# A change to a kernel

A Trainium2 kernel in raw Bass. Each change is traced through the code before it is run; then its result is given, and at the end why.

## The inputs

From the reference program:

~~~python
D_MODEL = 1024
BATCH = 1
SEQ = 512
DEPTH = 1
MOBA_HEADS = 8
MOBA_HEAD_DIM = 64
MOBA_BLOCK = 256
MOBA_TOPK = 3
MOBA_Q_CHUNK = 32
GLA_HEADS = 4
GLA_DK = D_MODEL // 2 // GLA_HEADS
GLA_DV = D_MODEL // GLA_HEADS
GLA_GATE_RANK = 16
GLA_GATE_TAU = 16.0
GLA_CHUNK = 64
T5_BUCKETS = 32
T5_MAX_DIST = 128
D_FF = 4 * D_MODEL
EPS = 1e-6
MOBA_WIDTH = MOBA_HEADS * MOBA_HEAD_DIM
GLA_K_WIDTH = GLA_HEADS * GLA_DK
GLA_V_WIDTH = GLA_HEADS * GLA_DV
IN_SPLIT_SIZES = (MOBA_WIDTH, MOBA_WIDTH, MOBA_WIDTH,
                  GLA_K_WIDTH, GLA_K_WIDTH, GLA_V_WIDTH, GLA_GATE_RANK, GLA_V_WIDTH,
                  D_MODEL, D_MODEL)
IN_SPLIT_POINTS = tuple(sum(IN_SPLIT_SIZES[:i + 1]) for i in range(len(IN_SPLIT_SIZES) - 1))
D_IN = sum(IN_SPLIT_SIZES)
DEPTH_2 = 2
FOX_HEADS = 8
FOX_HEAD_DIM = 64
FOX_WIDTH = FOX_HEADS * FOX_HEAD_DIM
RET_HEADS = 4
RET_HEAD_DIM = 128
RET_WIDTH = RET_HEADS * RET_HEAD_DIM
MIX_WIDTH = FOX_WIDTH + RET_WIDTH
D_FF_2 = 4 * D_MODEL
def setup_inputs(seed=0):
    out = dict(first_inputs(seed))
    for name, value in second_inputs(seed + 1).items():
        if name != "x":
            out[name + "_2"] = value
    return out
def setup_inputs(seed=0):
    import zlib
    import numpy as np
    out = dict(_drawn_inputs(seed))
    spreads = {}
    factors = {'moba_q_norm_g': 8.0,
     'moba_k_norm_g': 8.0,
     'gla_gate_bias': 3.581,
     'gla_out_norm_g': 3.25,
     'ret_gn_g_2': 8.0}
    for name, (base, spread) in spreads.items():
        noise = np.random.default_rng([zlib.crc32(name.encode()), seed]).standard_normal(out[name].shape)
        drawn = base * np.exp(spread * noise) if base else spread * noise
        out[name] = jnp.asarray(drawn.astype(out[name].dtype))
    for name, factor in factors.items():
        out[name] = (out[name] * factor).astype(out[name].dtype)
    return out
~~~

## The kernel

This version passes the check below. Parts that the changes do not touch are left out, as marked.

~~~python
from contextlib import ExitStack
import numpy as np
import concourse.bass as bass
from concourse import mybir
F32 = mybir.dt.float32
F32R = mybir.dt.float32r
BF16 = mybir.dt.bfloat16
U32 = mybir.dt.uint32
ALU = mybir.AluOpType
ACT = mybir.ActivationFunctionType
AX = mybir.AxisListType
KB = 1024
S = 512
NEG = -1.0e30
C_ID, C_BLK, C_GM, C_CM, C_COS, C_SIN, C_DEC, C_OH, C_END = 0, 128, 256, 384, 512, 1024, 1536, 3584, 4224
V_G1, V_G2, V_MQ, V_MK, V_GB, V_GO, V_LN1G, V_LN1B, V_LN2G, V_LN2B, V_RG, V_BF, V_T5, V_END = (
    0, 8, 16, 17, 18, 22, 24, 40, 56, 72, 88, 96, 98, 106)
def constants():
    c = np.zeros((128, C_END), np.float32)
# ... lines 20 to 26 stand in the diff
    c[:, C_COS:C_COS + S] = np.cos(ang)
    c[:, C_SIN:C_SIN + S] = np.sin(ang) * np.where(p < 64, 1.0, -1.0)[:, None]
    d = (np.arange(S)[None, :] - p[:, None]).astype(np.float64)
    for h in range(4):
        lg = np.log(1.0 - 2.0 ** (-5.0 - h))
        c[:, C_DEC + S * h:C_DEC + S * h + S] = np.where(d >= 0, np.exp(lg * np.maximum(d, 0)), 0.0)
    dist = 511 - np.arange(639)
    large = 16 + (np.log(np.maximum(dist, 1) / 16.0) / np.log(8.0) * 16).astype(np.int64)
    bucket = np.where(dist < 16, np.maximum(dist, 0), np.minimum(large, 31))
    row = np.where(dist < 0, 32, bucket)
    c[row, C_OH + np.arange(639)] = 1.0
    return c
def flat(ws):
    out = []
    for w in ws:
        if w is None:
            continue
        if isinstance(w, list):
            out += flat(w)
        else:
            out.append(w)
    return out
class Sem:
    def __init__(self, handle):
        self.h, self.n = handle, 0
class Queue:
    def __init__(self, sem):
        self.sem, self.ops, self.seen = sem, [], {}
    def op(self, fn, *waits, sem=None, inc=1, signal=True):
        need = {}
        for s, v in flat(waits):
            if v > self.seen.get(s, 0):
                need[s] = max(need.get(s, 0), v)
        self.seen.update(need)
        s = (sem or self.sem) if signal else None
        if s:
            s.n += inc
        self.ops.append((list(need.items()), fn, s, inc))
        return (s, s.n) if s else None
# ... lines 66 to 72 left out
def build(nc, xT, w_in, gate_up, w_bm, w_bg, w_out, w_up, w_down, w_in2, w_out2, w_ff1, w_ff2,
          consts, params, out, vrev, cneg):
    ctx = ExitStack()
    with ctx:
        base = -(-nc.sbuf_base // 64) * 64
        def at(name, off_kb, shape, dt=F32):
            return nc.alloc_sbuf_tensor_at(name, shape, dt, offset=base + int(off_kb * KB))
        def sem(name):
            return Sem(ctx.enter_context(nc.semaphore(name)))
        PE, V, A, G, SP = (Queue(sem(n)) for n in ("s_pe", "s_dve", "s_act", "s_pool", "s_sp"))
# ... lines 83 to 93 left out
        g0 = 112
# ... lines 95 to 97 left out
        onev = at("onev", g0 + 2, [128, 128])
        prm = at("prm", g0 + 2.5, [128, V_END])
# ... lines 100 to 104 left out
        tB = at("tB", g0 + 7, [128, S])
        accq = at("accq", g0 + 9, [128, S])
        g0 -= 1
        H = at("H", g0 + 12, [128, 8, S])
        ident, blk = cst[:, 0:128], cst[:, 128:256]
# ... lines 110 to 112 left out
        banks = [ctx.enter_context(nc.psum_tensor(f"ps{i}", [128, 512], F32)) for i in range(8)]
        free = [None] * 8
# ... lines 115 to 117 left out
        def slab(src, k0, k1, c0, c1, kind):
            v = src.rearrange("(k p) c -> p k c", p=128)[:, k0:k1, c0:c1]
            nk, ncol = k1 - k0, c1 - c0
            cuts = {"T": [(0, nk, j, min(j + 128, ncol)) for j in range(0, ncol, 128)],
# ... lines 122 to 127 left out
        def pair_cols(src, j):
            v = src.rearrange("(k p) c -> p k c", p=128)
# ... lines 130 to 133 left out
        def cols(src, c0, c1, k0=0, k1=8):
            for c in range(c0, c1, 256):
                slab(src, k0, k1, c, min(c + 256, c1), "T")
        def values(src, c0, c1):
            for c in range(c0, c1, 512):
                for k in (0, 4):
                    slab(src, k, k + 4, c, c + 512, "V")
# ... lines 141 to 180 left out
        def load_slab():
# ... lines 182 to 185 left out
            for part, (v, nk, ncol, o) in enumerate(slabs[n]):
                if n == 0 and part:
                    t_x.append(load_x(0))
# ... lines 189 to 206 left out
        def prepare():
# ... lines 208 to 212 left out
            n, part, (k0, k1, c0, c1), last = pieces[i]
            _, nk, ncol, o = slabs[n][part]
            src = stage[n % 2][:, o:o + nk * ncol].rearrange("p (k c) -> p k c", k=nk)[:, k0:k1, c0:c1]
# ... lines 216 to 222 left out
            t_hi = A.op(lambda e: e.activation(hi, src, ACT.Copy), st_landed[n, part], w_free[u], sem=s_whi)
            t_lo = V.op(lambda e: e.tensor_tensor(lo, src, hi.bitcast(F32), ALU.subtract),
# ... lines 225 to 228 left out
            if last:
# ... lines 230 to 242 left out
        def product(o, w, k, c, x, kx, first, last, *waits, tok=slice(0, S), t_x=None):
            hi, lo, t_hi, t_lo = w
            PE.op(lambda e: e.matmul(o, hi[:, k, c], x.hi[:, kx, tok], start=first, stop=False),
                  t_hi, t_x or x.t[kx], list(waits), signal=False)
            PE.op(lambda e: e.matmul(o, hi[:, k, c], x.lo[:, kx, tok], start=False, stop=False), signal=False)
            return PE.op(lambda e: e.matmul(o, lo[:, k, c], x.hi[:, kx, tok], start=False, stop=last),
                         t_lo, sem=s_wpe, signal=last)
# ... lines 250 to 253 left out
        def gemm(x, nk, evac, more=0):
            i, w = piece(more=more)
            width = w[0].shape[2]
            for c0 in range(0, width, 128):
# ... lines 258 to 260 left out
                for k in range(nk):
                    t = product(o, w, k, slice(c0, c0 + m), x, k, k == 0, k == nk - 1, free[b] if k == 0 else None)
# ... lines 263 to 266 left out
        def gemm_thin(x, dst, wait):
            i, (w, _, t_hi, t_lo) = piece()
            n, b = w.shape[2], next_bank()
            m = n - 32
            for k in range(8):
                for v in (x.hi, x.lo):
                    last = k == 7 and v is x.lo
                    t = PE.op(lambda e, k=k, v=v, last=last: e.matmul(
                        banks[b][0:n, :], w[:, k, :], v[:, k, :], start=(k == 0 and v is x.hi), stop=last),
                        t_hi, t_lo, x.t[k], free[b] if k == 0 else None, sem=s_wpe, signal=last)
# ... lines 277 to 280 left out
            free[b] = V.op(lambda e: e.tensor_tensor(dst, dst, banks[b][0:m, :], ALU.add), t)
            return free[b]
        def gemm_pair(x, evac0, evac1, order=range(8), between=None):
            two = [(piece(), next_bank()) for _ in range(2)]
            for n, k in enumerate(order):
                for (i, w), b in two:
                    t = product(banks[b][:, :], w, k, slice(0, 128), x, k, n == 0, n == 7, free[b] if n == 0 else None)
# ... lines 288 to 296 left out
        def gemm_tok(x, evac):
            first = state["bank"]
            for q in range(4):
                i, (hi, lo, t_hi, t_lo) = piece()
                for n in range(4):
                    b = (first + n) % 4
                    for k in range(2):
                        kk = 2 * q + k
                        sl = slice(128 * n, 128 * n + 128)
# ... lines 306 to 319 left out
        background, pace = [], [0.0, 0.0]
# ... lines 321 to 330 left out
        def tick():
# ... lines 332 to 336 left out
            pace[1] += pace[0]
            while pace[1] >= 1.0:
                pace[1] -= 1.0
                step_background()
        def later(*what):
            for f in what:
                for _ in range(3):
                    yield
                f()
        def spaced(what, n):
            for f in what:
                for _ in range(n):
                    yield
# ... lines 350 to 353 left out
        def split(x, k, src, t_src, sc=None, after=None):
            hi, lo = x.hi[:, k, :], x.lo[:, k, :]
            if sc is None:
                t1 = A.op(lambda e: e.activation(hi, src, ACT.Copy), t_src, x.free, after)
                t2 = V.op(lambda e: e.tensor_tensor(lo, src, hi.bitcast(F32), ALU.subtract), t1, t_src, x.free, after)
            else:
                t1 = A.op(lambda e: e.activation(hi, src, ACT.Copy, scale=sc), t_src, x.free, after)
                t2 = V.op(lambda e: e.scalar_tensor_tensor(out=lo, in0=src, scalar=sc, in1=hi.bitcast(F32),
                                                           op0=ALU.mult, op1=ALU.subtract), t1, t_src, x.free, after)
            x.t[k] = [t1, t2]
            return [t1, t2]
# ... lines 365 to 369 left out
        t_prm = A.op(lambda e: e.dma_start(prm[:, :], params), sem=s_c[4], inc=16)
        t_x = []
        load_slab()
        t_x += [load_x(k) for k in (1, 2, 3)]
# ... lines 374 to 376 left out
        c3 = V.op(lambda e: e.memset(onev[:, :], 1.0 / 256))
# ... lines 378 to 384 left out
        gup = at("gup", g0 + 92, [16, 512])
        t_gup = A.op(lambda e: e.dma_start(gup[:, :], gate_up), sem=s_c[7], inc=16)
# ... lines 387 to 389 left out
        sq = [at("sq0", g0 + 80, [128, S]), at("sq1", g0 + 82, [128, S])]
        sq_free, rb_free = [None, None], [None]
        lhs = at("t5col", g0 + 72, [33, 128])
        t5 = bass.AP(tensor=prm[:, :].tensor, offset=V_T5, ap=[[V_END, 33], [1, 8], [0, 16]])
        t_l = V.op(lambda e: e.tensor_copy(lhs[:, :].rearrange("p (h c) -> p h c", h=8), t5), t_prm)
        t_acc = None
        for k in range(8):
            split(P, k, H[:, k, :], [t_x[k // 2], t_prm], prm[:, V_G1 + k:V_G1 + k + 1])
            if k == 0:
                prepare()
            t_s = A.op(lambda e, k=k: e.activation(sq[k % 2][:, :], H[:, k, :], ACT.Square), t_x[k // 2], sq_free[k % 2])
            if k == 0:
                t_acc = V.op(lambda e: e.tensor_copy(accq[:, :], sq[0][:, :]), t_s, done(PE))
            else:
                t_acc = V.op(lambda e, k=k: e.tensor_tensor(accq[:, :], accq[:, :], sq[k % 2][:, :], ALU.add),
                             t_s, t_acc)
            sq_free[k % 2] = t_acc
        t_xread = [t_s, t_acc, P.t[7]]
        t_maskf = V.op(lambda e: e.tensor_copy(maskf[:, :], cm2[:, 128:256]), t_cm2)
        c8 = V.op(lambda e: e.tensor_copy(gmask[:, :], cm2[:, 0:128]), t_cm2)
        c9 = V.op(lambda e: e.tensor_scalar(mqs, prm[:, V_MQ:V_MQ + 1], 0.125, None, ALU.mult), t_prm)
        t_const = [c9, t_prm, t_cst]
        def rms_scale(t_acc, rb_use=None):
            t_m = PE.op(lambda e: e.matmul(banks[4][:, :], onec[:, :], accq[:, :], start=True, stop=True),
                        t_acc, free[4], t_const)
            t = A.op(lambda e: e.activation(tB[:, :], banks[4][:, :], ACT.Ln, bias=epsc), t_m, rb_free[0], t_const)
            free[4] = t
            t = A.op(lambda e: e.activation(rB[:, :], tB[:, :], ACT.Exp, scale=-0.5), t, rb_use)
# ... lines 418 to 420 left out
        def first_scale():
# ... lines 422 to 425 left out
            t = A.op(lambda e: e.activation(rcol[:, 4:8], banks[5][:, 0:4], ACT.Ln, bias=epsc), t_m)
            free[5] = t
            t_rtok.append(A.op(lambda e: e.activation(rtok, rcol[:, 4:8], ACT.Exp, scale=-0.5), t))
# ... lines 429 to 438 left out
        gqk = at("gqk", 80, [128, 8, S])
        gv = at("gv", 96, [128, 4, 1024])
        nm, sm, ri = stat[:, 0:32], stat[:, 32:64], stat[:, 64:96]
        def t5_bias():
            rev = at("rev", g0 + 69, [128, 640])
            t = []
            for b, c in ((6, 0), (7, 320)):
                t_m = PE.op(lambda e, b=b, c=c: e.matmul(banks[b][:, 0:320], lhs[:, :], oh[:, c:c + 320], start=True,
                                                         stop=True), t_l, t_oh, free[b])
                t.append(V.op(lambda e, b=b, c=c: e.tensor_copy(rev[:, c:c + 320], banks[b][:, 0:320]), t_m))
                free[b] = t[-1]
            many = bass.AP(tensor=rev[:, :].tensor, offset=0, ap=[[640, 128], [0, 8], [1, 640]])
# ... lines 451 to 453 left out
        def load_E(h, *waits):
            src = bass.AP(tensor=vrev.tensor, offset=vrev.offset + 127 + h * 128 * 640, ap=[[639, 128], [1, S]])
            t_E[h] = G.op(lambda e: e.dma_start(Eb[h % 2][:, :], src), list(waits), sem=s_E[h % 2], inc=16)
        def to_sb(dst, t_r):
            def f(o, t, dst=dst):
                return V.op(lambda e: e.tensor_tensor(dst, o, rB[0:o.shape[0], :], ALU.mult), t, t_r)
            return f
        def hp(h):
            return slice(64 * (h % 2), 64 * (h % 2) + 64)
        s_dup = [[sem(f"s_dup{p}{i}") for i in range(2)] for p in range(2)]
        class Heads:
            def __init__(self, ring):
                self.ring, self.t, self.last_score = ring, {}, {}
            def ready(self, h):
# ... lines 468 to 476 left out
            def queries(self, j, src, t, sc, *waits):
                wait = [self.room(j), list(waits)]
                ts = []
                for h in (2 * j, 2 * j + 1):
                    qs, r, other = self.tiles(h)[0], hp(h), hp(h + 1)
                    hi, x = qs[r, :], src[r, :]
                    t1 = A.op(lambda e, hi=hi, x=x: e.activation(hi, x, ACT.Copy, scale=sc), t, wait)
                    t2 = V.op(lambda e, hi=hi, x=x, qs=qs, other=other: e.scalar_tensor_tensor(
                        out=qs[other, :], in0=x, scalar=sc, in1=hi.bitcast(F32), op0=ALU.mult, op1=ALU.subtract), t1, t)
                    self.t.setdefault(h, []).append([t1, t2])
                    ts += [t1, t2]
                return ts
            def keys(self, j, src, t, *waits):
                wait = [self.room(j), list(waits)]
                ts = []
                for h in (2 * j, 2 * j + 1):
                    _, kh, kl = self.tiles(h)
                    r, other, s = hp(h), hp(h + 1), s_dup[j % 2][h % 2]
                    hi, lo, x = kh[r, :], kl[r, :], src[r, :]
                    t1 = A.op(lambda e, hi=hi, x=x: e.activation(hi, x, ACT.Copy), t, wait)
                    t2 = V.op(lambda e, hi=hi, lo=lo, x=x: e.tensor_tensor(lo, x, hi.bitcast(F32), ALU.subtract), t1, t)
                    G.op(lambda e, hi=hi, kh=kh, other=other: e.dma_start(kh[other, :], hi), t1, wait, sem=s, inc=16)
                    t3 = G.op(lambda e, lo=lo, kl=kl, other=other: e.dma_start(kl[other, :], lo), t2, wait, sem=s, inc=16)
                    self.t.setdefault(h, []).append([t1, t2, t3])
                    ts += [t1, t2]
# ... lines 502 to 507 left out
        def qk_square(heads, m, t_in):
            v, s = val[m % 2], sq[m % 2]
            t = A.op(lambda e: e.activation(s[:, :], v[:, :], ACT.Square), t_in, sq_free[m % 2])
            after_ticks(7, lambda: qk_mean(heads, m, t))
        def qk_mean(heads, m, t):
            s = sq[m % 2]
# ... lines 514 to 516 left out
            t = PE.op(lambda e: e.matmul(banks[b][:, :], blk, s[:, :], start=True, stop=True), t, free[b], t_const)
            sq_free[m % 2] = free[b] = t
            owed.append(lambda: qk_scale(heads, m, t, b))
            after_ticks(2, settle)
        def qk_scale(heads, m, t, b):
            j, v, s = m // 2, val[m % 2], sq[m % 2]
            t = A.op(lambda e: e.activation(tB[:, :], banks[b][:, :], ACT.Ln, bias=epsc), t, rb_free[0])
            free[b] = t
            t = A.op(lambda e: e.activation(s[:, :], tB[:, :], ACT.Exp, scale=-0.5), t)
            rb_free[0] = t
            gain = prm[:, V_MK:V_MK + 1] if m % 2 else mqs
            t = V.op(lambda e: e.scalar_tensor_tensor(out=v[:, :], in0=v[:, :], scalar=gain, in1=s[:, :],
                                                      op0=ALU.mult, op1=ALU.mult), t)
            sq_free[m % 2] = t
# ... lines 531 to 534 left out
        def softmax_heads(heads, vv, t_v, bias_of, finished):
# ... lines 536 to 540 left out
            def scores(n):
# ... lines 542 to 545 left out
                bias, t_b = biases[n]
# ... lines 547 to 553 left out
                t = V.op(lambda e: e.tensor_tensor_reduce(p[:, 0:w], banks[sb][:, 0:w], bias, -1.0, 3.0e38,
                                                          ALU.add, ALU.min, nm[:, c:c + 1]), t, t_b, pS_free[n % len(pS)])
                free[sb] = bias_read[n % 2] = bias_done[n] = t
                t_max[n] = t
            def exponentials(n):
# ... lines 559 to 561 left out
                t_exp[n] = A.op(lambda e: e.activation(p[:, 0:w], p[:, 0:w], ACT.Exp, bias=nm[:, c:c + 1], scale=-1.0,
# ... lines 563 to 566 left out
            def normalise(n):
                if 0 <= n < 32:
                    w, p = 128 * (n % 4 + 1), pS[n % len(pS)]
                    t_norm[n] = A.op(lambda e: e.activation(p[:, 0:w], p[:, 0:w], ACT.Copy, scale=ri[:, n:n + 1]), t_ri[n])
            def turn(n):
# ... lines 572 to 574 left out
                for j in range(i + 1):
                    t2 = PE.op(lambda e, j=j: e.transpose(banks[6][:, 128 * j:128 * j + 128],
                                                          p[:, 128 * j:128 * j + 128], ident), t, free[6])
                pS_free[n % len(pS)] = t2
                hi, lo = (x[:, i:4 * i + 1:3, :] for x in (hi_T, lo_T))
                src = banks[6][:, 0:w].rearrange("p (j q) -> p j q", j=i + 1)
                t = A.op(lambda e: e.activation(hi, src, ACT.Copy), t2, PT_free[0])
                t2 = V.op(lambda e: e.tensor_tensor(lo, src, hi.bitcast(F32), ALU.subtract), t, t2)
                free[6] = [t, t2]
                t_pt.setdefault(h, []).append([t, t2])
            def weigh(h):
                o = banks[7][:, :]
                for j in range(4):
                    for x in (hi_T, lo_T):
                        last = j == 3 and x is lo_T
                        t = PE.op(lambda e, j=j, x=x, last=last: e.matmul(
                            o[:, 128 * j:S], vv[:, j, h, :], x[:, 4 * j:3 * j + 4, :].rearrange("p b c -> p (b c)"),
                            start=(j == 0 and x is hi_T), stop=last), t_pt[h], t_v, free[7], signal=last)
                PT_free[0] = free[7] = t
                def end():
                    free[7] = finished(h, o, t)
                owed.append(end)
            bias_for(0)
            bias_for(1)
            for n in range(-3, 32):
                while not heads.ready((n + 3) // 4):
                    yield
# ... lines 602 to 605 left out
                yield
# ... lines 607 to 613 left out
                yield
            settle()
            yield
            weigh(7)
            yield
            settle()
        def split_values(vv, b, o, t, sc, *waits):
            o8 = o.rearrange("p (h d) -> p h d", h=8)
            hi, lo = vv[:, b, :, 0:64], vv[:, b, :, 64:128]
            t1 = A.op(lambda e: e.activation(hi, o8, ACT.Copy, scale=sc), t, list(waits))
            t2 = V.op(lambda e: e.scalar_tensor_tensor(out=lo, in0=o8, scalar=sc, in1=hi.bitcast(F32),
                                                       op0=ALU.mult, op1=ALU.subtract), t1, t)
            return [t1, t2]
        def both_halves(dst, o, t, *waits):
            t1 = A.op(lambda e: e.activation(dst, o[64:128, :], ACT.Copy), t, list(waits))
            return V.op(lambda e: e.tensor_tensor(dst, o[0:64, :], dst, ALU.add), t1, t)
# ... lines 630 to 634 left out
        def ev_val(m):
            def ev(o, t):
                t1 = V.op(lambda e: e.tensor_tensor(val[m % 2][:, :], o, rB[:, :], ALU.mult),
# ... lines 638 to 655 left out
            return ym_t[h // 2]
        def moba_bias(h, i):
            if i == 1 and 1 <= h < 7:
                load_E(h + 1, bias_done[4 * h - 1])
            return Eb[h % 2][:, 128 * (3 - i):S], t_E[h]
        background.append(softmax_heads(moba, vv, t_mv, moba_bias, moba_done))
        glow = at("glow", g0 + 94, [16, 512])
        t_glow = []
        pace[0] = 0.42
        t_gqk = [None] * 8
        def ev_gqk(j):
            def ev(o, t):
                t_gqk[j] = to_sb(gqk[:, j, :], t_rB)(o, t)
                return t_gqk[j]
            return ev
        for ev in (ev_val(2), ev_val(3), ev_gqk(0), ev_gqk(1), ev_val(4), ev_val(5), ev_gqk(2), ev_gqk(3),
                   ev_gqk(4), ev_val(6), ev_val(7), ev_gqk(5), ev_gqk(6), ev_gqk(7)):
            gemm(P, 8, ev)
        t_gv = []
        for half in range(2):
            def ev_gv(b, o, t, half=half):
                t_gv.append(V.op(lambda e: e.tensor_scalar(gv[:, b, 512 * half:512 * half + 512], o, rtok[:, b:b + 1],
                                                           None, ALU.mult), t, t_rtok))
                return t_gv[-1]
            gemm_tok(P, ev_gv)
        finish_background()
        t = gemm_thin(P, glow[:, :], None)
        t_glow.append(V.op(lambda e: e.tensor_tensor(glow[:, :], glow[:, :], rB[0:16, :], ALU.mult), t, t_rB))
        t_moba = [ym_t, PT_free, pS_free, free[4:8]]
        go = at("go", g0 + 28, [128, 8, S])
        gm = at("gm", g0 + 44, [128, 8, S])
        on = at("on", g0 + 60, [128, 8, S])
        Sst = at("Sst", g0 + 12, [128, 8, 256])
        b16 = at("b16", g0 + 20, [128, S])
        tm1 = at("tm1", g0 + 22, [128, S])
# ... lines 691 to 697 stand in the diff
        tg1 = V.op(lambda e: e.memset(AT[:, :, :], 0.0), t_moba, t_rB, t_rtok)
        t_on = [None] * 4
        def log_sigmoid(z, bias, n, t, w_a, w_b, dst_a, dst_b):
            t1 = A.op(lambda e: e.activation(dst_a, z, ACT.Abs, bias=bias), t, w_a)
            t1 = A.op(lambda e: e.activation(dst_a, dst_a, ACT.Exp, scale=-1.0), t1)
            t1 = A.op(lambda e: e.activation(dst_a, dst_a, ACT.Ln, bias=1.0), t1)
# ... lines 704 to 810 stand in the diff
                t_go[j] = V.op(lambda e: e.tensor_tensor(go[:, j, :], o, rB[:, :], ALU.mult), t, t_rB, t_moba)
                return t_go[j]
            gemm(P, 8, ev)
        for j in range(8):
            def ev(o, t, j=j):
                t_gm[j] = V.op(lambda e: e.tensor_tensor(gm[:, j, :], o, rB[:, :], ALU.mult), t, t_rB, t_moba)
                return t_gm[j]
            gemm(P, 8, ev)
        finish_background()
        t_gg = [None] * 8
        gh = at("gh", g0 + 12, [128, 8, S])
        def gate_output(j):
            s = sq[j % 2]
            t = A.op(lambda e: e.activation(s[:, :], go[:, j, :], ACT.Sigmoid), t_go[j], sq_free[j % 2])
            t = V.op(lambda e: e.tensor_tensor(s[:, :], go[:, j, :], s[:, :], ALU.mult), t)
            t = V.op(lambda e: e.tensor_tensor(go[:, j, :], on[:, j, :], s[:, :], ALU.mult), t, t_on)
            sq_free[j % 2] = t
            t_go[j] = t
        def sigmoid_of(x, j, ts):
            ts[j] = A.op(lambda e: e.activation(x[:, j, :], x[:, j, :], ACT.Sigmoid), ts[j])
        t_gla = done(PE, V, A)
        for j in range(4):
            split(Q, j, ym[:, j, :], [ym_t[j], t_on, t_gla])
        background.append(spaced([lambda j=j: gate_output(j) for j in range(8)], 3))
        background.append(spaced([lambda j=j: sigmoid_of(gm, j, t_gm) for j in range(8)], 3))
        pace[0] = 1.0
        for j in range(8):
            def ev(o, t, j=j):
                t_gg[j] = V.op(lambda e: e.tensor_tensor(gh[:, j, :], o, rB[:, :], ALU.mult), t, t_gla)
                return t_gg[j]
            gemm(P, 8, ev)
        finish_background()
        background.append(spaced([lambda j=j: sigmoid_of(gh, j, t_gg) for j in range(8)], 1))
        background.append(spaced([lambda j=j: split(P, j, go[:, j, :], t_go[j]) for j in range(8)], 2))
        xr = at("xr", g0 + 60, [128, 8, S])
        t_x = SP.op(lambda e: e.dma_start(xr[:, :, :], xv),
                    done(PE, V, A), sem=s_c[10], inc=16)
        jj = [0]
        def ev_bm(o, t):
            j = jj[0]
            jj[0] += 1
            t_gm[j] = V.op(lambda e: e.tensor_tensor(gm[:, j, :], o, gm[:, j, :], ALU.mult), t, t_gm[j])
            return t_gm[j]
        for _ in range(4):
            gemm(Q, 4, ev_bm)
        finish_background()
        for j in range(8):
            def ev(o, t, j=j):
                t1 = V.op(lambda e: e.tensor_tensor(gh[:, j, :], o, gh[:, j, :], ALU.mult), t, t_gg[j])
                t2 = V.op(lambda e: e.tensor_tensor(gh[:, j, :], gh[:, j, :], gm[:, j, :], ALU.add), t1, t_gm[j])
                t_gg[j] = t2
# ... lines 862 to 866 left out
        for j in range(8):
            def ev(o, t, j=j):
                t_h[j] = V.op(lambda e: e.tensor_tensor(H[:, j, :], o, xr[:, j, :], ALU.add), t, t_x, Q.t[j])
                return t_h[j]
            gemm(Q, 8, ev)
            split(P, j, H[:, j, :], t_h[j], prm[:, V_G2 + j:V_G2 + j + 1])
            s = sq[j % 2]
            t_s = A.op(lambda e, j=j, s=s: e.activation(s[:, :], H[:, j, :], ACT.Square), t_h[j], sq_free[j % 2])
            if j == 0:
                t_acc = V.op(lambda e: e.tensor_copy(accq[:, :], sq[0][:, :]), t_s, done(PE))
            else:
                t_acc = V.op(lambda e, s=s: e.tensor_tensor(accq[:, :], accq[:, :], s[:, :], ALU.add), t_s, t_acc)
            sq_free[j % 2] = t_acc
        rl = [at("rl0", g0 + 28, [128, S]), at("rl1", g0 + 30, [128, S])]
        fq2 = [at("f0", g0 + 32, [128, S]), at("f1", g0 + 34, [128, S])]
        def hidden(scale_tok=None):
            t_start = done(PE, V, A)
            rl_free, f_free = [t_start, t_start], [t_start, t_start]
            def up(j, o, t):
# ... lines 886 to 888 left out
                else:
                    t_r = V.op(lambda e: e.scalar_tensor_tensor(out=r[:, :], in0=o, scalar=0.0, in1=rB[:, :],
                                                                op0=ALU.max, op1=ALU.mult),
# ... lines 892 to 897 left out
        def ff(up, first, begun, whole):
            for g in range(4):
                for j in range(begun if g == 0 else 0, 8):
                    gemm(P, 8, lambda o, t, j=j: up(j, o, t))
                for j in range(whole if g == 3 else 8):
                    def ev(o, t, j=j, g=g):
                        if first and g == 0:
                            t_h[j] = V.op(lambda e: e.scalar_tensor_tensor(
                                out=H[:, j, :], in0=H[:, j, :], scalar=first, in1=o, op0=ALU.mult, op1=ALU.add),
                                t, t_h[j])
                        else:
                            t_h[j] = V.op(lambda e: e.tensor_tensor(H[:, j, :], H[:, j, :], o, ALU.add), t, t_h[j])
# ... lines 910 to 913 left out
                    if g == 3:
                        yield j
# ... lines 916 to 920 left out
        for j in (6, 7):
            def ev(o, t, j=j):
                t_h[j] = V.op(lambda e: e.tensor_tensor(H[:, j, :], H[:, j, :], o, ALU.add), t, t_h[j])
# ... lines 924 to 926 left out
        alpha = float(4 ** 0.25)
# ... lines 928 to 932 left out
        halves = (slice(0, 256), slice(256, 512))
        class Norm:
# ... lines 935 to 938 left out
            def tile(self, j):
                if j == 0:
                    self.acc = V.op(lambda e: e.tensor_copy(accq[:, :], H[:, 0, :]), t_h[0], self.start)
                else:
                    self.acc = V.op(lambda e: e.tensor_tensor(accq[:, :], accq[:, :], H[:, j, :], ALU.add),
                                    t_h[j], self.acc)
                if j == 1:
                    background.append(spaced([self.centre], 3))
                    pace[0] = 1.0
                for k in {2: (0,), 3: (1, 2), 4: (3, 4)}.get(j, ()):
                    self.deviate(k, slice(0, S))
            def centre(self):
                t = PE.op(lambda e: e.matmul(banks[4][:, :], onec[:, :], accq[:, :], start=True, stop=True),
                          self.acc, free[4])
                self.t_c = free[4] = A.op(lambda e: e.activation(cB[:, :], banks[4][:, :], ACT.Copy, scale=4.0),
                                          t, self.start)
                self.acc = [self.acc, t]
            def deviate(self, k, sl):
                t = V.op(lambda e: e.tensor_tensor(d8[:, k, sl], H[:, k, sl], cB[:, sl], ALU.subtract),
# ... lines 958 to 962 left out
                s = sq[k % 2]
                t = A.op(lambda e: e.activation(s[:, sl], d8[:, k, sl], ACT.Square), t, sq_free[k % 2])
                self.d[k] = [self.d[k], t]
                self.pending.append((k, sl, s, t))
                if len(self.pending) > 1:
                    self.add()
            def add(self):
                while self.pending:
                    k, sl, s, t = self.pending.pop(0)
                    self.acc2 = V.op(lambda e, sl=sl, s=s: e.tensor_tensor(acc2[:, sl], acc2[:, sl], s[:, sl], ALU.add),
                                     t, self.acc2)
                    sq_free[k % 2] = self.acc2
            def late(self, j, sl):
                self.acc = V.op(lambda e: e.tensor_tensor(accq[:, sl], accq[:, sl], H[:, j, sl], ALU.add),
                                t_h[j], self.acc)
                self.deviate(j, sl)
        class Half:
# ... lines 980 to 982 left out
            def mean(self):
# ... lines 984 to 986 left out
                self.t_m = free[4] = A.op(lambda e: e.activation(muB[:, sl], banks[4][:, sl], ACT.Copy), t, n.start)
                t = V.op(lambda e: e.tensor_tensor(qB[:, sl], muB[:, sl], cB[:, sl], ALU.subtract), self.t_m, n.start)
                self.q = A.op(lambda e: e.activation(qB[:, sl], qB[:, sl], ACT.Square), t)
            def minus(self, *ks):
                sl = self.sl
                for k in ks:
                    self.y[k] = V.op(lambda e, k=k: e.tensor_tensor(d8[:, k, sl], H[:, k, sl], muB[:, sl], ALU.subtract),
                                     self.t_m, t_h[k], self.n.d[k])
            def scale(self):
# ... lines 996 to 998 left out
                t = V.op(lambda e: e.tensor_tensor(qB[:, sl], banks[5][:, sl], qB[:, sl], ALU.subtract), t, self.q)
                free[5] = t
                t = A.op(lambda e: e.activation(tB[:, sl], qB[:, sl], ACT.Ln, bias=eps5), t, rb_free[0])
                self.r = A.op(lambda e: e.activation(rB[:, sl], tB[:, sl], ACT.Exp, scale=-0.5), t, n.start)
            def times(self, *ks):
                sl = self.sl
                for k in ks:
                    t = V.op(lambda e, k=k: e.tensor_tensor(d8[:, k, sl], d8[:, k, sl], rB[:, sl], ALU.mult),
                             self.r, self.y[k])
                    g, b = (prm[:, v + k:v + k + 1] for v in (self.vg, self.vb))
                    self.fin[k] = A.op(lambda e, k=k, g=g, b=b: e.activation(H[:, k, sl], d8[:, k, sl], ACT.Identity,
                                                                             bias=b, scale=g), t)
                    if self.keep:
                        self.sub[k] = A.op(lambda e, k=k: e.activation(P.hi[:, k, sl], H[:, k, sl], ACT.Copy),
                                           self.fin[k], P.free)
            def lows(self, *ks):
                sl = self.sl
                for k in ks if self.keep else ():
                    t = V.op(lambda e, k=k: e.tensor_tensor(P.lo[:, k, sl], H[:, k, sl], P.hi[:, k, sl].bitcast(F32),
                                                            ALU.subtract), self.sub[k])
                    self.sub[k] = [self.sub[k], t]
        def last_three(norm, scale, vg, vb, nxt, out_half=None, last_wide=False):
            tail = [piece(1) for _ in range(3)]
            low = [next_bank() for _ in range(3)]
            high = [next_bank(), 6, 7]
            A_, B_ = (Half(norm, sl, vg, vb, nxt is not None) for sl in halves)
            def part(p, hf, ks, then=True):
                sl, (i, w), b = halves[hf], tail[p], (low, high)[hf][p]
                for k in ks:
                    t = product(banks[b][:, sl], w, k, slice(0, 128), Q, k, k == 0, k == 7, free[b], tok=sl)
# ... lines 1029 to 1031 left out
                if scale:
                    t1 = V.op(lambda e: e.scalar_tensor_tensor(out=H[:, j, sl], in0=H[:, j, sl], scalar=scale,
                                                               in1=banks[b][:, sl], op0=ALU.mult, op1=ALU.add),
                              t, t_h[j])
                else:
                    t1 = V.op(lambda e: e.tensor_tensor(H[:, j, sl], H[:, j, sl], banks[b][:, sl], ALU.add),
# ... lines 1038 to 1051 left out
            norm.add()
# ... lines 1053 to 1056 left out
            A_.scale()
# ... lines 1058 to 1066 left out
            norm.add()
            if nxt:
                two = [(piece(1), next_bank()) for _ in range(3)]
            def head(half, ks):
                for k in ks if nxt else ():
                    for (i, w), b in two:
                        t = product(banks[b][:, half.sl], w, k, slice(0, 128), P, k, k == 0, k == 7, free[b],
                                    tok=half.sl, t_x=half.sub[k])
                        if k == 7 and half is B_:
# ... lines 1076 to 1084 left out
            B_.scale()
# ... lines 1086 to 1109 left out
            sq_free[:] = [norm.acc2, norm.acc2]
            if nxt:
                t = head(B_, range(8))
                for (_, b), ev in zip(two, nxt):
# ... lines 1114 to 1116 left out
        pS = [at(f"x_pS{i}", g0 + 12 + 2 * i, [128, S]) for i in range(2)] + [rB, tB]
# ... lines 1118 to 1135 left out
        parked = bass.AP(tensor=vrev.tensor, offset=vrev.offset, ap=[[S, 128], [128 * S, 8], [1, S]])
        def decay(h):
            return dec[:, h - 1, :] if h else accq[:, :]
        for L in range(2):
            t_ph = done(V, A, PE)
            s_l = [sem(f"s_L{L}_{i}") for i in range(5)]
            s_cb = [sem(f"s_cb{L}_{i}") for i in range(2)]
# ... lines 1143 to 1159 left out
            def ev_fl(o, t, L=L):
                t3, t2 = log_sigmoid(o, prm[0:8, V_BF + L:V_BF + L + 1], 8, t, t_ph, t_ph, lsg, lsb)
# ... lines 1162 to 1183 left out
            def load_cb(h, L=L):
                src = cneg[L][h:h + 1, :]
# ... lines 1186 to 1220 left out
            def ev_r(j):
                def ev(o, t):
                    sc = 1.0 if j < 4 else float(128 ** -0.5)
                    t1 = V.op(lambda e: e.scalar_tensor_tensor(out=rdst(j), in0=o, scalar=sc, in1=tab[:, 0, :],
                                                               op0=ALU.mult, op1=ALU.mult), t, t_tab, t_ph, Q.free)
                    t2 = V.op(lambda e: e.scalar_tensor_tensor(out=rb[0:64, :], in0=o[64:128, :], scalar=sc,
                                                               in1=tab[64:128, 1, :], op0=ALU.mult, op1=ALU.mult),
                              r_free[0])
                    t3 = V.op(lambda e: e.scalar_tensor_tensor(out=rb[64:128, :], in0=o[0:64, :], scalar=sc,
# ... lines 1230 to 1263 left out
            def retention():
                it_free, norm = t_fox, iter(())
                for h in range(4):
# ... lines 1267 to 1288 left out
                    t_o = A.op(lambda e, h=h: e.activation(yr[:, h, :], banks[6][:, :], ACT.Copy), t, t_fox)
# ... lines 1290 to 1313 left out
            t_s = [A.op(lambda e, j=j: e.activation(sg[:, j, :], rg[:, j, :], ACT.Sigmoid), t_rg[j], t_fox)
                   for j in range(4)]
            t_s = [V.op(lambda e, j=j: e.tensor_tensor(sg[:, j, :], sg[:, j, :], yr[:, j, :], ALU.mult), t_s[j], t_y[j])
# ... lines 1317 to 1356 left out
        def _(e):
# ... lines 1358 to 1360 left out
        def _(e):
            G.run(e)
        @block.scalar
        def _(e):
            A.run(e)
        @block.vector
        def _(e):
            V.run(e)
        @block.tensor
        def _(e):
            PE.run(e)
def kernel(**inputs):
# ... lines 1373 to 1379 left out
    prm = _np.zeros((128, V_END), _np.float32)
    prm[:, V_G1:V_G1 + 8] = column(a["norm1_g"][0])
    prm[:, V_G2:V_G2 + 8] = column(a["norm2_g"][0])
    for at, name in ((V_MQ, "moba_q_norm_g"), (V_MK, "moba_k_norm_g")):
# ... lines 1384 to 1387 left out
    for at, name in ((V_LN1G, "ln1_g_2"), (V_LN1B, "ln1_b_2"), (V_LN2G, "ln2_g_2"), (V_LN2B, "ln2_b_2")):
# ... lines 1389 to 1404 left out
    vrev = nc.dram_tensor("vrev", (8, 128, 640), _mybir.dt.float32, kind="Internal").ap()
    cneg = nc.dram_tensor("cneg", (2, 8, 512), _mybir.dt.float32, kind="Internal").ap()
# ... lines 1407 to 1411 left out
~~~

## The check

Each version is built for the chip and then run in the instruction-level simulator with its race detector on. The run must end, and the outputs must be finite and agree with the reference within bounds. A version can fail by a data race, a semaphore race, a deadlock, NaN or inf, wrong values, a read of memory that it has not written, or a refusal by the build. The simulator fills memory that was never written with NaN and refuses most reads of bytes that still belong to an earlier tile. The race detector takes semaphore waits and drains, with what follows from them, as order. Queue order serves between TensorE's matmuls and transposes, except in the row-tile case below; on another engine it does not order a compute instruction's write after an earlier compute instruction's read, whatever the distance. It also counts as data races, when nothing orders them, two engines on one PSUM bank and 32-partition quadrant, reads included; two matmuls from different row tiles of one tiling mode into one bank and quadrant; and two Pool instructions in which different Q7 cores both read or both write the same 16 partitions, the cores being counted from each operand's start partition. A wait on an engine's compute instruction covers its earlier compute instructions. Most reads of SBUF or PSUM bytes last written under another tensor's name are refused, padding included.

## Change 1, to the kernel above

~~~diff
--- before.py
+++ after.py
@@ -20,7 +20,7 @@
     p = np.arange(128)
     c[:, C_ID:C_ID + 128] = np.eye(128)
     c[:, C_BLK:C_BLK + 128] = (p[:, None] // 64 == p[None, :] // 64) / 64.0
-    c[:, C_GM:C_GM + 128] = (p[:, None] // 64 == p[None, :] // 64) & (p[:, None] <= p[None, :])
+    c[:, C_GM:C_GM + 128] = p[:, None] <= p[None, :]
     c[:, C_CM:C_CM + 128] = np.where(p[None, :] <= p[:, None], 0.0, NEG)
     inv = (np.float32(10000.0) ** (-np.arange(64, dtype=np.float32) / np.float32(64))).astype(np.float32)
     ang = inv[p % 64][:, None] * np.arange(S, dtype=np.float32)[None, :]
@@ -691,7 +691,7 @@
         tm2 = at("tm2", g0 + 24, [128, S])
         rst = at("rst", g0 + 26, [128, S])
         kiv = at("kiv", g0 + 76, [128, S])
-        kdT = at("kdT", g0 + 78, [128, 4, 128])
+        kdT = at("kdT", g0 + 78, [128, 3, 128])
         AT = at("AT", g0 + 10, [128, 4, 128])
         tg0 = V.op(lambda e: e.memset(rst[:, :], 1.0), t_moba)
         tg0 = V.op(lambda e: e.memset(rst[:, 0:S:64], 0.0), tg0)
@@ -704,107 +704,121 @@
             t2 = V.op(lambda e: e.tensor_scalar(dst_b, z, bias, 0.0, ALU.add, ALU.min), t, t1, w_b)
             t3 = V.op(lambda e: e.tensor_tensor(dst_a, dst_b, dst_a, ALU.subtract), t2)
             return t3, t2
+        gst = at("gst", g0 + 79.5, [128, 16])
+        rd = dict.fromkeys(("scan", "exp", "kiv", "AT", "kdT", "T", "e"), [tg0, tg1])
+        def gates(hd):
+            qd, kt = gqk[:, hd, :], gqk[:, 4 + hd, :]
+            gd, ge = gst[:, 8 * (hd % 2):8 * (hd % 2) + 3], gst[:, 8 * (hd % 2) + 4:8 * (hd % 2) + 7]
+            t = PE.op(lambda e: e.matmul(banks[4][:, :], gup[:, 128 * hd:128 * hd + 128], glow[:, :],
+                                         start=True, stop=True), t_gup, t_glow, free[4])
+            bias = prm[:, V_GB + hd:V_GB + hd + 1]
+            t, t_z = log_sigmoid(banks[4][:, :], bias, 128, t, [rd["scan"], t_moba], [rd["exp"], t_moba],
+                                 tm1[:, :], tm2[:, :])
+            free[4] = t_z
+            t_b = rd["scan"] = V.op(lambda e: e.tensor_tensor_scan(b16[:, :], rst[:, :], tm1[:, :], 0.0, ALU.mult, ALU.add),
+                                    t, tg0, rd["exp"])
+            first, second = (bass.AP(tensor=b16[:, :].tensor, offset=o, ap=[[S, 128], [128, 3]]) for o in (128 + 63, 127))
+            t_g = V.op(lambda e: e.tensor_tensor(gd, first, second, ALU.add), t_b, rd["e"])
+            half = bass.AP(tensor=b16[:, :].tensor, offset=0, ap=[[S, 128], [128, 4], [1, 64]])
+            end = bass.AP(tensor=b16[:, :].tensor, offset=63, ap=[[S, 128], [128, 4], [0, 64]])
+            to = tm1[:, :].rearrange("p (n a c) -> p n a c", a=2, c=64)
+            t_x = V.op(lambda e: e.tensor_tensor(to[:, :, 0, :], half, end, ALU.subtract), t_b)
+            t_x = V.op(lambda e: e.tensor_copy(to[:, :, 1, :], b16[:, :].rearrange("p (n a c) -> p n a c", a=2, c=64)[:, :, 1, :]),
+                       t_x)
+            t_e = A.op(lambda e: e.activation(tm2[:, :], tm1[:, :], ACT.Exp, scale=1.0 / 16), t_x)
+            t_n = A.op(lambda e: e.activation(kiv[:, :], tm1[:, :], ACT.Exp, scale=-1.0 / 16), t_x, rd["kiv"])
+            rd["scan"] = t_n
+            rd["e"] = t_ge = A.op(lambda e: e.activation(ge, gd, ACT.Exp, scale=1.0 / 16), t_g, rd["T"])
+            t_q = rd["exp"] = V.op(lambda e: e.scalar_tensor_tensor(out=qd, in0=qd, scalar=float(128 ** -0.5),
+                                                                    in1=tm2[:, :], op0=ALU.mult, op1=ALU.mult),
+                                   t_e, t_gqk[hd])
+            t_k = V.op(lambda e: e.tensor_tensor(kiv[:, :], kiv[:, :], kt, ALU.mult), t_n, t_gqk[4 + hd])
+            return t_q, t_k, t_ge, ge
         def gla():
-            last = [tg0, tg1]
+            ready = gates(0)
+            for _ in range(7):
+                yield
             for hd in range(4):
-                qd, kt = gqk[:, hd, :], gqk[:, 4 + hd, :]
-                t = PE.op(lambda e, hd=hd: e.matmul(banks[4][:, :], gup[:, 128 * hd:128 * hd + 128], glow[:, :],
-                                                    start=True, stop=True), t_gup, t_glow, free[4])
-                bias = prm[:, V_GB + hd:V_GB + hd + 1]
-                t, t_z = log_sigmoid(banks[4][:, :], bias, 128, t, [last, t_moba], [last, t_moba],
-                                     tm1[:, :], tm2[:, :])
-                free[4] = t_z
-                t_b = V.op(lambda e: e.tensor_tensor_scan(b16[:, :], rst[:, :], tm1[:, :], 0.0, ALU.mult, ALU.add),
-                           t, tg0, last)
-                t_e = A.op(lambda e: e.activation(tm2[:, :], b16[:, :], ACT.Exp, scale=1.0 / 16), t_b)
-                t_n = A.op(lambda e: e.activation(kiv[:, :], b16[:, :], ACT.Exp, scale=-1.0 / 16), t_b, last)
-                t_q = V.op(lambda e, qd=qd: e.scalar_tensor_tensor(out=qd, in0=qd, scalar=float(128 ** -0.5),
-                                                                   in1=tm2[:, :], op0=ALU.mult, op1=ALU.mult),
-                           t_e, t_gqk[hd])
-                t_ki = V.op(lambda e, kt=kt: e.tensor_tensor(kiv[:, :], kiv[:, :], kt, ALU.mult), t_n, t_gqk[4 + hd])
-                b3 = b16[:, :].rearrange("p (n c) -> p n c", c=64)
-                bl = bass.AP(tensor=b16[:, :].tensor, offset=63, ap=[[S, 128], [64, 8], [0, 64]])
-                t_d = V.op(lambda e: e.tensor_tensor(tm1[:, :].rearrange("p (n c) -> p n c", c=64), b3, bl,
-                                                     ALU.subtract), t_b)
-                t_d = A.op(lambda e: e.activation(tm1[:, :], tm1[:, :], ACT.Exp, scale=-1.0 / 16), t_d)
-                t_d = V.op(lambda e, kt=kt: e.tensor_tensor(tm1[:, :], tm1[:, :], kt, ALU.mult), t_d)
-                yield
-                for _ in range(7):
-                    yield
+                qd = gqk[:, hd, :]
+                t_q, t_k, t_ge, ge = ready
                 for i in range(4):
                     sl = slice(128 * i, 128 * i + 128)
                     t = PE.op(lambda e, sl=sl, qd=qd: e.matmul(banks[4][:, sl], kiv[:, sl], qd[:, sl],
-                                                               start=True, stop=True), t_q, t_ki, free[4])
+                                                               start=True, stop=True), t_q, t_k, free[4])
                 gmb = bass.AP(tensor=gmask[:, :].tensor, offset=0, ap=[[128, 128], [0, 4], [1, 128]])
                 t_at = V.op(lambda e: e.copy_predicated(AT[:, :, :], gmb, banks[4][:, :].rearrange(
-                    "p (i c) -> p i c", i=4)), t, last, t_const)
+                    "p (i c) -> p i c", i=4)), t, rd["AT"], t_const)
                 free[4] = t_at
-                for i in range(4):
+                for i in range(3):
                     t = PE.op(lambda e, i=i: e.transpose(banks[5][:, 128 * i:128 * i + 128],
-                                                         tm1[:, 128 * i:128 * i + 128], ident), t_d, free[5])
-                t_kd = A.op(lambda e: e.activation(kdT[:, :, :], banks[5][:, :].rearrange("p (i d) -> p i d", i=4),
-                                                   ACT.Copy), t, last)
+                                                         kiv[:, 128 * i:128 * i + 128], ident), free[5])
+                rd["kiv"] = t
+                t_kd = A.op(lambda e: e.activation(kdT[:, 0:3, :], banks[5][:, 0:384].rearrange("p (i d) -> p i d", i=3),
+                                                   ACT.Copy), t, rd["kdT"])
                 free[5] = t_kd
                 yield
                 yield
-                t_s, t_sq = None, []
-                for n in range(7):
-                    r = slice(64 * (n % 2), 64 * (n % 2) + 64)
-                    b = 4 + n % 2
-                    t = PE.op(lambda e, n=n, r=r, b=b, hd=hd: e.matmul(
-                        banks[b][:, 0:256], kdT[r, n // 2, :], gv[r, n // 2, 256 * hd:256 * hd + 256],
+                if hd < 3:
+                    ready = gates(hd + 1)
+                t_T = [None] * 4
+                for n in range(3):
+                    b = 5 - n % 2
+                    t = PE.op(lambda e, n=n, b=b, hd=hd: e.matmul(
+                        banks[b][:, 0:256], kdT[:, n, :], gv[:, n, 256 * hd:256 * hd + 256],
                         start=True, stop=True), t_kd, t_gv, free[b])
+                    src = banks[b][:, 0:256]
+                    if n:
+                        t = V.op(lambda e, n=n, b=b: e.tensor_tensor(Sst[:, 4 + n, :], Sst[:, n, :], banks[b][:, 0:256],
+                                                                     ALU.add), t, t_T[n], rd["T"])
+                        free[b] = t
+                        src = Sst[:, 4 + n, :]
+                    t_T[n + 1] = A.op(lambda e, n=n, src=src, ge=ge: e.activation(Sst[:, n + 1, :], src, ACT.Copy,
+                                                                           scale=ge[:, n:n + 1]), t, t_ge, rd["T"])
                     if n == 0:
-                        t_s = V.op(lambda e, b=b: e.tensor_copy(Sst[:, 1, :], banks[b][:, 0:256]), t, last)
-                    else:
-                        t_s = V.op(lambda e, n=n, b=b: e.scalar_tensor_tensor(
-                            out=Sst[:, n + 1, :], in0=Sst[:, n, :], scalar=tm2[:, 64 * n + 63:64 * n + 64],
-                            in1=banks[b][:, 0:256], op0=ALU.mult, op1=ALU.add), t, t_s)
-                    free[b] = t_s
-                    if n % 2:
-                        yield
+                        free[b] = t_T[1]
+                    yield
+                rd["kdT"] = t_T[3]
                 yield
+                t_sq = []
                 for vh in range(2):
                     b = 6 + vh
-                    if vh:
-                        yield
                     for i in range(4):
                         PE.op(lambda e, i=i, b=b, vh=vh, hd=hd: e.matmul(
                             banks[b][:, 128 * i:128 * i + 128],
                             gv[:, i, 256 * hd + 128 * vh:256 * hd + 128 * vh + 128], AT[:, i, :],
                             start=(i == 0), stop=False, skip_group_check=True), t_at, t_gv, free[b], signal=False)
-                    for n in range(1, 8):
+                    for n in range(1, 4):
                         t = PE.op(lambda e, n=n, b=b, vh=vh, qd=qd: e.matmul(
-                            banks[b][:, 64 * n:64 * n + 64], Sst[:, n, 128 * vh:128 * vh + 128],
-                            qd[:, 64 * n:64 * n + 64], start=False, stop=(n == 7), skip_group_check=True), t_s)
+                            banks[b][:, 128 * n:128 * n + 128], Sst[:, n, 128 * vh:128 * vh + 128],
+                            qd[:, 128 * n:128 * n + 128], start=False, stop=(n == 3), skip_group_check=True), t_T[n])
                     o = on[:, 2 * hd + vh, :]
                     t_o = V.op(lambda e, b=b, o=o: e.tensor_copy(o, banks[b][:, :]), t, t_moba)
                     free[b] = t_o
-                    t_l = t
-                    last = [t_l, t_o]
                     tt = A.op(lambda e, o=o, vh=vh: e.activation(sq[vh][:, :], o, ACT.Square), t_o, sq_free[vh])
                     t_sq.append(tt)
+                    yield
+                rd["AT"] = rd["T"] = t
                 yield
                 yield
                 t = V.op(lambda e: e.tensor_tensor(sq[0][:, :], sq[0][:, :], sq[1][:, :], ALU.add), t_sq)
                 sq_free[1] = t
                 yield
-                sq_free[0] = tp = PE.op(lambda e: e.matmul(banks[5][:, :], onev[:, :], sq[0][:, :], start=True,
-                                                           stop=True), t, free[5], t_const)
+                yield
+                tp = PE.op(lambda e: e.matmul(banks[5][:, :], onev[:, :], sq[0][:, :], start=True,
+                                              stop=True), t, free[5], t_const)
                 t = A.op(lambda e: e.activation(tB[:, :], banks[5][:, :], ACT.Ln, bias=epsc), tp, rb_free[0])
                 free[5] = t
-                t = A.op(lambda e: e.activation(tm1[:, :], tB[:, :], ACT.Exp, scale=-0.5), t, last)
+                t = A.op(lambda e: e.activation(sq[0][:, :], tB[:, :], ACT.Exp, scale=-0.5), t)
                 rb_free[0] = t
                 for vh in range(2):
                     o = on[:, 2 * hd + vh, :]
                     t2 = V.op(lambda e, o=o, vh=vh: e.scalar_tensor_tensor(
-                        out=o, in0=o, scalar=prm[:, V_GO + vh:V_GO + vh + 1], in1=tm1[:, :],
+                        out=o, in0=o, scalar=prm[:, V_GO + vh:V_GO + vh + 1], in1=sq[0][:, :],
                         op0=ALU.mult, op1=ALU.mult), t)
-                t_on[hd] = t2
-                last = [last, t2, t_s, t_at]
+                t_on[hd] = sq_free[0] = t2
                 yield
         background.append(gla())
-        pace[0] = 0.70
+        pace[0] = 0.52
         t_go, t_gm = [None] * 8, [None] * 8
         for j in range(8):
             def ev(o, t, j=j):
~~~

### Trace

1. Hunks in order.
   - `constants()`: `C_GM` loses the 64-block factor and becomes `p <= c` over 128x128. It feeds `gmask` through `cm2`.
   - `kdT` shrinks from [128,4,128] to [128,3,128] at g0+78.
   - New `gst` [128,16] at g0+79.5, and a dict `rd` of release tokens replacing `last`.
   - New `gates(hd)`: gate matmul in bank 4, log-sigmoid, scan, `gd`, centring into `tm1`, `tm2`/`kiv`/`ge` exponentials, `qd` and `kiv` products.
   - `gla()`: scores in bank 4, three transposes in bank 5, next head's `gates` issued early, three 128-key state products in banks 5,4,5, `Sst` slots 1-3 and 5-6, outputs in banks 6 and 7, and the norm scale kept in `sq[0]` instead of `tm1`.
   - `pace[0]` goes from 0.70 to 0.52.

2. Space. `kdT` is 3*128*4 = 1536 B, so it covers g0+78 to g0+79.5. `gst` is 64 B from there, and `sq0` starts at g0+80 (same g0 = 111). The old `kdT` owned these bytes, so no new neighbour appears. Columns 3, 7, 11 and 15 of `gst` are never written; do they get read? `gd` is 3 columns and `ge` 3 columns, and the reads use `ge[:, n:n+1]` with n = 0..2. They do not.

3. Algebra of the centring. `rst` is zero at every 64th position, so `b16` restarts at 0, 64, 128 and so on. For chunk 0, `tm1[c] = b[c] - b[63]` for c < 64 and `b[c]` for c >= 64, so both halves are relative to the middle. For a query at 100 and a key at 10, q gets exp(b[100]/16) and k gets exp(-(b[10]-b[63])/16). The product holds b[100] + b[63] - b[10], which is the log decay from 10 to 100. Within one half the offset cancels.

4. State algebra. The product n sums k·v relative to the middle of chunk n. Moving to the next middle needs the second half of chunk n plus the first half of chunk n+1. `second` has offset 127 and `first` 191, both stepping 128. For n=0 these are 127 and 191; for n=2, 383 and 447, inside 512. T1 = ge0·KV0, T2 = ge1·(T1+KV1), T3 = ge2·(T2+KV2). Outputs for n = 1..3 use `Sst[:, n]` with `qd[:, 128n:128n+128]`. The fourth chunk's KV is not needed, so three transposes suffice. The mask must now admit cross-half pairs, which `p <= c` does; `AT` starts as zeros and masked places stay zero.

5. Could exponents overflow? A half spans 64 steps at a scale of 1/16, the same span as the old 64-chunk `kiv`. The largest new product is a masked pair, second-half key with first-half query, where two growths multiply. It reaches only PSUM and `copy_predicated` drops it. For overflow the mean of -log sigmoid over 128 steps would have to be about 11. The input generator's draws are left out, but the inputs are scaled to a mild gate, so finite values are the likely case.

6. `tm1`, `tm2` and `b16` across heads. `gates(hd+1)` writes `tm1` by `Abs` waiting `rd["scan"]`, which is `t_n`, the last reader on ScalarE; `t_e` precedes it there. Scan and centring on VectorE precede `t_x`, on which `t_n` waited. `tm2` is rewritten with `rd["exp"] = t_q`, its last reader. The scan rewrites `b16` after waiting on `t3`, issued on VectorE after `t_g` and `t_x` of the head before, so a wait on it covers them. The Trainium skill (VectorE page) says the pipeline drain does not make a same-engine read-after-write safe. Here `t_x` waits `t_b`, the copy waits `t_x`, and `t_b` waits `t`.

7. `kiv`. Is the transpose reading `kiv` with only `free[5]` as its wait? The score matmuls just before it on TensorE waited `t_k`, and the queue cannot pass that wait. In the other direction, `t_n` of the next head waits `rd["kiv"] = t`, the third transpose. The scores, including the fourth block, are earlier on TensorE and so covered.

8. `gst` slots. Head 2 writes `gd` in slot 0 after `rd["e"]`, the `t_ge` of head 1, later on ScalarE than head 0's. `ge` of head hd+1 reuses the slot of hd-1. It waits `rd["T"]`, the last output matmul of hd-1, which waited `t_T[3]`. For hd=0 the slot is fresh. `ready` is unpacked before `gates(hd+1)` rebinds it, and the later lambdas bind `ge=ge`, so head hd's scale is the right one.

9. Banks, middle head. Bank 4: scores, then `t_at`; the gate matmul waits `t_at`; `Abs` and `t2` read it in order, since `t2` waits `t1`; `free[4] = t_z`. KV n=1 waits that, VectorE adds from it and `free[4] = t`, and the next scores wait on it. Bank 5: transposes, `t_kd`, KV0, `free[5] = t_T[1]`, KV2, VectorE `t`, the `onev` matmul, Ln. No two engines meet unordered. For hd=3 no gates run and KV1 waits `t_at`.

10. `Sst` and `kdT`. ScalarE writes slot 1 after `rd["T"]`, so the previous head's matmuls are done, as are VectorE's reads of slots 1 and 2, which preceded `t_T[3]`. VectorE's `Sst[4+n]` waits `t_T[n]` and `rd["T"]`. Slots 0, 4 and 7 are never read. `rd["kdT"] = t_T[3]` follows the VectorE read of KV2, hence all three KV matmuls. Each slice now has 128 rows, so the old pair of row tiles is gone.

11. Output banks. `start=(i == 0)` marks one first matmul. The Trainium skill (PSUM page) says it clears the bits of the whole bank on the quadrants written, so i = 1..3 overwrite their columns and n = 1..3 add. Those wait `t_T[n]`, and VectorE's copy waits the last one.

12. `sq[0]` as scale. ScalarE's Exp writes it with wait `t`, the Ln, which waited `tp`, the TensorE reader, which itself waited on the VectorE sum. `sq_free[0] = t2` is the second `on` multiply, and the next head's Square waits it. `sq[1]` is released by the sum.

13. Operands and closures. A column `scale` on a Copy activation, and an ACT read of PSUM, are supported by the ScalarE instruction. `hd`, `gd`, `half`, `end` and `to` are locals of each `gates` call, so late binding does not mix heads. Every wait names an operation already recorded, so no cycle can form. The pace alters interleaving only, and `finish_background()` drains the rest.

14. Weighing. The riskiest new access is the early rewrite of `kiv` and `tm1` by `gates(hd+1)` while head hd is unfinished. `rd["kiv"] = t` and `rd["scan"] = t_n` close it. The residual risk is the masked-score range in step 5, judged remote. The forecast is that it passes.

Verdict before the run: it passes the check (chance of passing: 88 in 100).

### Result

The version passed the check. It also gave the right result on a Trainium2 chip.

## Why change 1 passed

A near version failed with a data race:

~~~text
RaceCondition: Single-core race (core 0)
READ(gst_127) without proper synchronization with prior op WRITE(kiv_124) which is Activation instruction #210, but this READ is only synchronized with Activation instructions through #208.
Prior Instruction I-1593 : ACT Activation out=[dt.float32@kiv_124_set:[[512, 128], [1, 512]]] in=[dt.float32@tm1_121_set:[[512, 128], [1, 512]], 0, -0.0625, 0] func=ActivationFunctionType.Exp  update:S[s_act]++1
Current Instruction I-1594 : ACT Activation out=[dt.float32@gst_127_set+4:[[8, 128], [1, 3]]] in=[dt.float32@gst_127_set:[[8, 128], [1, 3]], 0, 0.0625, 0] func=ActivationFunctionType.Exp  update:S[s_act]++1
~~~

From that version to this one:

~~~diff
--- before.py
+++ after.py
@@ -692,5 +692,5 @@
         rst = at("rst", g0 + 26, [128, S])
         kiv = at("kiv", g0 + 76, [128, S])
-        kdT = at("kdT", g0 + 78, [128, 4, 128])
+        kdT = at("kdT", g0 + 78, [128, 3, 128])
         AT = at("AT", g0 + 10, [128, 4, 128])
         tg0 = V.op(lambda e: e.memset(rst[:, :], 1.0), t_moba)
@@ -705,9 +705,9 @@
             t3 = V.op(lambda e: e.tensor_tensor(dst_a, dst_b, dst_a, ALU.subtract), t2)
             return t3, t2
-        gst = at("gst", g0 + 78 - 0.25, [128, 8])
-        gd, ge = gst[:, 0:3], gst[:, 4:7]
+        gst = at("gst", g0 + 79.5, [128, 16])
         rd = dict.fromkeys(("scan", "exp", "kiv", "AT", "kdT", "T", "e"), [tg0, tg1])
         def gates(hd):
             qd, kt = gqk[:, hd, :], gqk[:, 4 + hd, :]
+            gd, ge = gst[:, 8 * (hd % 2):8 * (hd % 2) + 3], gst[:, 8 * (hd % 2) + 4:8 * (hd % 2) + 7]
             t = PE.op(lambda e: e.matmul(banks[4][:, :], gup[:, 128 * hd:128 * hd + 128], glow[:, :],
                                          start=True, stop=True), t_gup, t_glow, free[4])
@@ -734,5 +734,5 @@
                                    t_e, t_gqk[hd])
             t_k = V.op(lambda e: e.tensor_tensor(kiv[:, :], kiv[:, :], kt, ALU.mult), t_n, t_gqk[4 + hd])
-            return t_q, t_k, t_ge
+            return t_q, t_k, t_ge, ge
         def gla():
             ready = gates(0)
@@ -741,5 +741,5 @@
             for hd in range(4):
                 qd = gqk[:, hd, :]
-                t_q, t_k, t_ge = ready
+                t_q, t_k, t_ge, ge = ready
                 for i in range(4):
                     sl = slice(128 * i, 128 * i + 128)
@@ -773,5 +773,5 @@
                         free[b] = t
                         src = Sst[:, 4 + n, :]
-                    t_T[n + 1] = A.op(lambda e, n=n, src=src: e.activation(Sst[:, n + 1, :], src, ACT.Copy,
+                    t_T[n + 1] = A.op(lambda e, n=n, src=src, ge=ge: e.activation(Sst[:, n + 1, :], src, ACT.Copy,
                                                                            scale=ge[:, n:n + 1]), t, t_ge, rd["T"])
                     if n == 0:
~~~

The easiest place to break is where the new `gst` lives. `kiv` starts at g0+76 and holds 512 floats, 2048 B, so it ends at g0+78. The near version put `gst` at `g0 + 78 - 0.25`, which is byte 1792 of `kiv`, its columns 448 to 455. The message names exactly this: ACT I-1593 writes `kiv` with `Exp` and I-1594 reads `gst`, synchronised only through Activation #208 while the write is #210. The deciding rule comes from the code's addresses and the message: queue order on ACT does not order the pair. A wait alone would not have served, since that `Exp` would also overwrite the `gd` values.

Here `gst = at("gst", g0 + 79.5, [128, 16])` lies after `kdT` [128, 3, 128], whose 1536 B run from g0+78 to g0+79.5. Its 64 B end below `sq0` at g0+80. Three transposes fill only three blocks, so the cut is safe.

The near version also had one `ge` for all heads. `gates(hd + 1)` is issued before the state copies of head hd, so the next head's values would likely have replaced those still to be read (not run). The two slots chosen by `hd % 2`, with `ge=ge` bound, prevent that.

The trace in hindsight. The forecast was right. Step 2 decided the address: `kdT` of 1536 B ends at g0+79.5, `gst` takes 64 B and `sq0` begins at g0+80. Step 8 decided the two slots and the release through `rd["T"]`. Step 14 ranked the early rewrite of `kiv` and `tm1` as riskiest; the near version broke at the placement of `gst`, which step 2 had closed. Step 5 rested on left-out input draws; the result settles that doubt for the inputs run, and 88.7·16/128 is about 11 as written.

To carry over. When a change carves a small new buffer out of hand-placed memory, compute the end of each neighbour in bytes; when it also issues the next iteration early, check that values the current iteration has still to read have their own slot.
